# A change to a kernel

A Trainium2 kernel in raw Bass. Each change is traced through the code before it is run; then its result is given, and at the end why.

## The inputs

From the reference program:

~~~python
D_MODEL = 1024
BATCH = 1
SEQ = 256
DEPTH = 2
HEAD_DIM = 64
A_HEADS = 8
A_KV_HEADS = 2
A_GROUP = A_HEADS // A_KV_HEADS
A_WINDOW = 128
A_BLOCK = 128
A_BAND_BLOCKS = 3
B_HEADS = 8
GRID_W = 64
B_MAX_ROWS = 8
B_WIN_C = 16
B_QBLOCK_C = 16
B_KBAND_C = 32
FFN_HIDDEN = -(-8 * D_MODEL // (3 * 256)) * 256
ROPE_THETA = 10000.0
EPS = 1e-6
NEG = -1e30
A_Q_W = A_HEADS * HEAD_DIM
A_KV_W = A_KV_HEADS * HEAD_DIM
B_W = B_HEADS * HEAD_DIM
IN_WIDTHS = [A_Q_W, A_KV_W, A_KV_W, B_W, B_W, B_W, D_MODEL, D_MODEL]
IN_COLS = sum(IN_WIDTHS)
IN_SPLITS = np.cumsum(IN_WIDTHS)[:-1].tolist()
N_HEADS_A = 8
HEAD_DIM_A = 64
D_A = N_HEADS_A * HEAD_DIM_A
ATTN_PATTERNS = ((128, 1), (512, 4), (2048, 16))
ATTN_BLOCK = 128
NUM_BUCKETS = 32
MAX_DISTANCE = 2048
N_HEADS_M = 4
HEAD_DIM_M = 128
D_M = N_HEADS_M * HEAD_DIM_M
CONV_K = 4
MLSTM_CHUNK = 128
P_IN = 3 * D_A + 2 * D_M
D_FF = 2816
N_EXPERTS = 8
TOP_K = 2
D_FF_E = 3584
N_DENSE = (DEPTH + 1) // 2
N_MOE = DEPTH // 2
def setup_inputs(seed=0):
    out = dict(first_inputs(seed))
    for name, value in second_inputs(seed + 1).items():
        if name != "x":
            out[name + "_2"] = value
    return out
def setup_inputs(seed=0):
    import zlib
    import numpy as np
    out = dict(_drawn_inputs(seed))
    spreads = {}
    factors = {'attn_norm_g': 7.415,
     'q_norm_a': 8.0,
     'k_norm_a': 8.0,
     'sink_a': 8.0,
     'q_norm_b': 8.0,
     'k_norm_b': 8.0,
     'rel_bias_b': 2.836,
     'rel_bias_2': 3.507,
     'b_gate_2': 8.0,
     'conv_b_2': 8.0,
     'm_norm_g_2': 25.453,
     'router_b_2': 8.0}
    for name, (base, spread) in spreads.items():
        noise = np.random.default_rng([zlib.crc32(name.encode()), seed]).standard_normal(out[name].shape)
        drawn = base * np.exp(spread * noise) if base else spread * noise
        out[name] = __import__('jax').numpy.asarray(drawn.astype(out[name].dtype))
    for name, factor in factors.items():
        out[name] = (out[name] * factor).astype(out[name].dtype)
    return out
~~~

## The kernel

This version passes the check below. Parts that the changes do not touch are left out, as marked.

~~~python
import concourse.bass as bass
from concourse import mybir
from contextlib import ExitStack
import math
import numpy as np
NEG = -1e30
EPS = 1e-6
LN_EPS = 1e-5
ALPHA = 4.0 ** 0.25
NRAW = 3
NSET = 3
SLOT = 2048
# ... lines 13 to 112 left out
    def mark(self, *key):
        self.n += self.step
        self.value[key] = self.n
        return self.sem, self.step
    def at(self, *key):
        return self.sem, self.value[key] if self.counted else self.value.get(key, 0)
# ... lines 119 to 123 left out
        self.number, self.at, self.uses, self.emptied = {}, 0, [0] * 8, []
    def again(self):
        self.at, self.uses = 0, [0] * 8
# ... lines 127 to 154 left out
    def wait_ge(self, sem, value):
        return self
# ... lines 157 to 159 left out
    def wait_ge(self, sem, value):
        if self.passed.get(id(sem), 0) < value:
            self.passed[id(sem)] = value
            self.q.wait_ge(sem, value)
# ... lines 164 to 181 left out
        self.source, at = [], 0
# ... lines 183 to 194 left out
        self.place, self.before, self.turn = [], [], []
# ... lines 196 to 211 left out
def program(nc, x_d, pos_d, ws_d, vec_d, row_d, ln_d, rel_d, relb_d, rw_d, cst_d, one_d, lnc_d, out_d):
# ... lines 213 to 215 left out
    AX = mybir.AxisListType
# ... lines 217 to 219 left out
    with ctx:
# ... lines 221 to 227 left out
        X = sb("X", 2048)
        h_at = (nc.sbuf_base + 31) // 32 * 32
        HH, HL = sb("HH", 2048, f32r), sb("HL", 2048, f32r)
# ... lines 231 to 244 left out
        def at(name, offset, n, dt=f32):
            assert offset + n <= 22016
            return nc.alloc_sbuf_tensor_at(name, [128, n], dt, offset=arena_at + 4 * offset)
        U = at("U", 0, 7168)
        GT = at("GT", 7168, 4096)
        LB = [at("L0", 11264, 2048), at("L1", 13312, 2048)]
        PT = at("PT", 15360, 2048)
# ... lines 252 to 286 left out
        both = [(n + str(t), c) for t in range(2) for n, c in
                (("ss", 2), ("ms", 1), ("rs", 1), ("st", 12), ("ag", 2), ("ve", 1), ("rv", 1))]
        sm = shelf(0, both + [("F", 2)])
        sm.update(shelf(48, [(n + a + str(t), c) for t in range(2) for a, h in (("a", 10), ("b", 16))
                             for n, c in (("hss", h), ("hms", h), ("hrs", h))]
                        + [(n + a + str(t), 8) for t in range(2) for a in "ab" for n in ("mx", "nm", "su", "es", "rz")]))
        sm.update(shelf(48, [(n + "c" + str(t), 8) for t in range(2) for n in ("mx", "nm", "su", "rz")]
# ... lines 294 to 299 left out
        XV = X[:, :].rearrange("p (t n) -> p t n", t=2)
        HV = tuple(h[:, :].rearrange("p (k n) -> p k n", k=8) for h in (HH, HL))
# ... lines 302 to 305 left out
        bias_at = arena_at + 4 * 22016
        OA = [[v[:, :].rearrange("p (k n) -> p k n", k=4) for v in pair] for pair in (
# ... lines 308 to 314 stand in the diff
        flipped = CST[:, C_JJ:C_JJ + 128]
        KD = LB[0]
# ... lines 317 to 320 left out
        IFT = PT[:, 1024:1280]
# ... lines 322 to 328 left out
        def signal(name, step=1):
            signals.append(Signal(ctx.enter_context(nc.semaphore("s_" + name)), step))
            return signals[-1]
        landed = {n: ctx.enter_context(nc.semaphore("s_" + n)) for n in raws}
        x_in, cst_in, small_in = [signal(f"x{t}_in", 16) for t in range(2)], signal("cst_in", 16), signal("small_in", 16)
        ident_in, zeroed = signal("ident_in", 16), signal("zeroed")
        g_first, g_in, ln_in, bias_in = signal("g_first", 16), signal("g_in", 16), signal("ln_in", 16), signal("bias_in", 16)
        rel_in, masked = signal("rel_in", 16), signal("masked")
        scr_out, final_out = signal("scr_out", 16), signal("final_out", 16)
        hi, lo, used = signal("hi"), signal("lo"), signal("used")
        part = signal("part")
        square, mean, root, normed = signal("square"), signal("mean"), signal("root"), signal("normed")
        power = signal("power")
# ... lines 342 to 347 stand in the diff
        merged, mixed = signal("merged"), signal("mixed")
        conved, tanhed, xc = signal("conved"), signal("tanhed"), signal("xc")
        zed, forget, forget_exp, decay, inputs, forgets = (
            signal(n) for n in ("zed", "forget", "forget_exp", "decay", "inputs", "forgets"))
        guard_in, guard, weighed, quotient, ostat, oroot, onorm, turned = (
            signal(n) for n in ("guard_in", "guard", "weighed", "quotient", "ostat", "oroot", "onorm", "turned"))
        step, last_step = signal("step"), signal("last_step")
        router_split, gap, gap_exp, gate_done, chosen, tokens_in = (
            signal(n) for n in ("router_split", "gap", "gap_exp", "gate_done", "chosen", "tokens_in"))
        flag, select, selr, yhi, ydone = (signal(n) for n in ("flag", "select", "selr", "yhi", "ydone"))
# ... lines 358 to 362 left out
        T, A, V, G, S = (Engine(q) for q in (nc.tensor, nc.scalar, nc.vector, nc.gpsimd, nc.sync))
# ... lines 364 to 373 left out
        def t_turn_x(b, t):
            src = LB[0][:, 1024 * t:1024 * t + 1024] if b < 4 else XV[:, t, :]
            T.wait_ge(*ident_in.at())
            for c4 in range(2):
# ... lines 378 to 382 left out
                for c in range(4):
                    a = 512 * c4 + 128 * c
                    ins = T.q.transpose(room[:, 128 * c:128 * c + 128], src[:, a:a + 128], ident)
# ... lines 386 to 394 left out
        def t_first_products(s, b, n, keys, between, third):
            def ready(k, t):
                return out("h", b, t, k // 4)
            for t in range(2):
                room = groups.take(T, *keys[t])
                ins = t_rows(room, s, t, HV, ready, n, 0, 4)
                if t == 1:
                    ins.then_inc(*used.mark(s))
                t_rows(room, s + 1, t, HV, ready, n, 4, 4).then_inc(*groups.fill(*keys[t]))
# ... lines 404 to 408 left out
        def t_tokens(s, lhs, ready, n, keys):
            step_k = 8 if n <= 256 else 4
            rooms = {}
            for i, k0 in enumerate(range(0, 8, step_k)):
                for t, key in enumerate(keys):
# ... lines 414 to 418 left out
                    elif t == len(keys) - 1:
                        ins.then_inc(*used.mark(s + i))
                t_free(s + i, full(*keys[-1]) if k0 + step_k == 8 else used.at(s + i))
        def t_features(s, kt, cols, width, sides, keys):
            w = weights(s, kt, cols, width)
            for side, key in zip(sides, keys):
                room = groups.take(T, *key)
                for j, (a, c, rhs, ready) in enumerate(side):
# ... lines 427 to 434 left out
        def t_gate(l, j, parts=(0, 1)):
# ... lines 436 to 438 left out
            for a in parts:
                for k in range(8):
# ... lines 441 to 443 left out
                    ins = t_mm3(room[:, 256 * a:256 * a + 256], [v[:, k, a, :] for v in w],
                                [v[:, k, :] for v in HV], k == 0, k == 7)
# ... lines 446 to 448 left out
        def t_mix(l):
            def ready_a(k):
# ... lines 451 to 462 stand in the diff
                        t_weights(s, k)
                        for mark in ready(k):
# ... lines 465 to 470 left out
        def t_down(s, src, ready, kts, name, i, tiles, after_first=None, tail=None, between=()):
            rooms = {}
            def rows(t, s_, k, k0, halves=(0, 1)):
                w = weights(s_, 2, 1, 1024)
                for h in halves:
# ... lines 476 to 479 left out
                    ins = t_mm3(rooms[t, h][:, :], [v[:, k, 128 * t:128 * t + 128] for v in src],
# ... lines 481 to 522 left out
        def t_swiglu(s, lhs, ready, chunks, tiles, i, between=(), first=None):
# ... lines 524 to 533 left out
            for c, (c0, c1) in enumerate(chunks):
                n = c1 - c0
                if first and c == 0:
# ... lines 537 to 544 left out
                    for t in range(2):
                        t_rows(rooms[t], s + 3, t, HV, ready, n, 4, 4).then_inc(*groups.fill("gu", i, 0, t))
# ... lines 547 to 584 left out
        def t_outputs(l, a, t, kts, v, ready, backwards=False):
            room = groups.take(T, "to", l, a, t)
            for c in range(4):
                for i in range(kts):
                    T.wait_ge(*ready(i))
                    for p in range(2):
                        n = (2 * c + p) * kts + i
                        T.wait_ge(*out("pt", l, a, t, n // 4))
                        weights_t = PT[:, 128 * n:128 * n + 128]
# ... lines 594 to 605 left out
        def t_fold(l, name, n, src, ready, backwards=False):
            if backwards:
                T.wait_ge(*cst_in.at())
            for c2 in range(n // 256):
                room = groups.take(T, "fold", l, name, c2)
                for c in (2 * c2, 2 * c2 + 1):
                    for t in range(2):
                        for mark in ready(t):
                            T.wait_ge(*mark)
                        a = 256 * (c % 2) + 128 * t
                        dst, cols = room[:, a:a + 128], src(t)[:, 128 * c:128 * c + 128]
                        ins = t_mm(dst, cols, flipped, True, True) if backwards else T.q.transpose(dst, cols, ident)
                ins.then_inc(*groups.fill("fold", l, name, c2))
        def t_flip(l, src, j, n, ready):
            T.wait_ge(*cst_in.at())
            T.wait_ge(*ready)
            for c in range(n // 512):
                room = groups.take(T, "flip", l, c)
                t_mm(room[:, :], j, src[:, 512 * c:512 * c + 512], True, True).then_inc(*groups.fill("flip", l, c))
        def t_normed(l):
            return lambda k, t: out("h", 2 * l, t, k // 4)
        def t_block_one(l):
            s = BASE[l]
            def kva(t, ready):
                room = groups.take(T, "kva", l, t)
                t_rows(room, s + KVA, t, HV, ready, 256, 0, 8).then_inc(*groups.fill("kva", l, t))
            t_first_products(s + QA, 2 * l, 512, [("qa", l, t) for t in range(2)], lambda: t_turn_x(2 * l, 1), kva)
            t_free(s + KVA, full("kva", l, 1))
            if l == 0:
                room = groups.take(T, "table")
                T.wait_ge(*small_in.at())
                t_mm(room[0:8, 0:384], PT[0:32, 384:392], PT[0:32, 0:384], True, True).then_inc(*groups.fill("table"))
            t_tokens(s + QB, HV, t_normed(l), 512, [("qb", l, t) for t in range(2)])
            t_tokens(s + KB, HV, t_normed(l), 512, [("kb", l, t) for t in range(2)])
            t_tokens(s + VB, HV, t_normed(l), 512, [("vb", l, t) for t in range(2)])
            t_fold(l, "qa", 512, lambda t: QAT[t][:, 0:512], lambda t: [roped.at(l, t, 0)])
            t_fold(l, "ka", 256, lambda t: KD[:, 256 * t:256 * t + 256], lambda t: [roped.at(l, t, 2)])
# ... lines 643 to 648 left out
            def ready_a(h):
                return [out("fold", l, "qa", h // 4), out("fold", l, "ka", 0)]
            t_gate(l, 0)
            t_scores(l, "a", 0, q_a, k_a, 256, ready_a)
# ... lines 653 to 660 stand in the diff
            def k_b(h):
                a = 2560 + 256 * (h // 2)
                return QT[64 * (h % 2):64 * (h % 2) + 64, a:a + 256]
            def ready_b(h):
                return [out("fold", l, "qb", h // 4), out("fold", l, "kb", h // 4)]
            def v_a(h, i):
                return QAT[i][:, 640 + 64 * (h // 4):704 + 64 * (h // 4)]
            def v_b(h, i):
                return QBT[i][:, 1024 + 64 * h:1088 + 64 * h]
# ... lines 670 to 674 left out
            t_scores(l, "b", 0, q_b, k_b, 256, ready_b)
# ... lines 676 to 678 left out
            t_scores(l, "b", 1, q_b, k_b, 256, ready_b)
# ... lines 680 to 690 left out
        def t_feed_forward(l, s_hidden, s_down):
            turn = t_swiglu(s_hidden, HV, lambda k, t: out("h", 2 * l + 1, t, k // 4), F_CHUNKS, 2, l,
# ... lines 693 to 695 left out
        def t_block_two(l):
            s = BASE[l]
            def pair(c):
                return [[(0, c_, HV, lambda k: [out("h", 2 * l, t, k // 4) for t in range(2)]) for c_ in range(2)]]
# ... lines 700 to 738 left out
            def heads(name, w, src, ready):
# ... lines 740 to 892 left out
        def t_warm():
            T.wait_ge(*zeroed.at())
            for _ in range(5):
                t_mm(banks[7][:, :], PT[:, 1024:1152], PT[:, 1024:1536], True, True)
# ... lines 897 to 922 left out
        def a_part(dst, src, *key):
            A.wait_ge(*full(*key))
            A.q.activation(dst, src, ACT.Copy, scale=1.0).then_inc(*part.mark(*key))
        def a_turn_x(b, t):
            for c4 in range(2):
                a_part(HV[0][:, 4 * c4:4 * c4 + 4, 128 * t:128 * t + 128],
                       groups.bank("h", b, t, c4)[:, :].rearrange("p (c n) -> p c n", c=4), "h", b, t, c4)
        def a_turn_o(l, a, t, dst):
            a_part(dst[0][:, :, 128 * t:128 * t + 128],
                   groups.bank("to", l, a, t)[:, :].rearrange("p (c n) -> p c n", c=4), "to", l, a, t)
        def a_square(b, t):
            if b < 4:
                for h in range(2):
# ... lines 936 to 939 left out
                    A.q.activation(LB[1][:, 512 * h:512 * h + 512], XV[:, t, 512 * h:512 * h + 512], ACT.Square,
                                   accum_out=sm[f"ss{t}"][:, h:h + 1]).then_inc(*square.mark(b, t, h))
        def a_head_square(l, a, t):
            heads = 10 if a == "a" else 16
            src = QAT[t][:, 0:640] if a == "a" else QBT[t][:, 0:1024]
            for key in (("qa", l, t), ("kva", l, t)) if a == "a" else (("qb", l, t), ("kb", l, t)):
# ... lines 946 to 954 stand in the diff
            if l < 2:
                A.q.activation(GT[:, 512 * j:512 * j + 512], room[:, :], ACT.Tanh,
# ... lines 957 to 963 left out
        def a_exps(l, a, t, n, sinks=False):
            L = LB[t]
            nm, su = sm[f"nm{a}{t}"], sm[f"su{a}{t}"]
            A.wait_ge(*top.at(l, a, t))
            for h in range(8):
                A.q.activation(L[:, 256 * h:256 * h + n], L[:, 256 * h:256 * h + n], ACT.Exp, bias=nm[:, h:h + 1],
                               accum_out=su[:, h:h + 1]).then_inc(*raised.mark(l, a, t, h))
                if sinks and h == 0:
                    es = sm[f"es{a}{t}"]
                    A.wait_ge(*sinks_in.at(l, t))
                    A.q.activation(es, es, ACT.Exp).then_inc(*sink_exp.mark(l, t))
        def a_turn_p(l, a, t, heads, kts):
            for c in range(0, heads * kts // 4, 2):
                if a == "a" and t == 0:
                    A.wait_ge(*hsum.at(l, "b", 1))
                a_copy(PT[:, 512 * c:512 * c + 512], ("pt", l, a, t, c), 512)
# ... lines 980 to 989 left out
        def a_gain_load(b):
# ... lines 991 to 995 left out
            elif b == 2:
# ... lines 997 to 999 left out
            elif b in (5, 6, 7):
# ... lines 1001 to 1065 left out
        def a_block_one(l):
# ... lines 1067 to 1069 left out
            a_copy(QAT[0][:, 0:512], ("qa", l, 0), 512)
            a_copy(QAT[0][:, 512:768], ("kva", l, 0), 256)
            a_hi(s + KVA + 2)
            if l == 0:
# ... lines 1074 to 1078 left out
                A.q.dma_start(scr, PT[0:8, 512:896]).then_inc(*scr_out.mark())
# ... lines 1080 to 1082 left out
            a_copy(QBT[0][:, 0:512], ("qb", l, 0), 512)
# ... lines 1084 to 1087 left out
            a_copy(QBT[0][:, 512:1024], ("kb", l, 0), 512)
            a_hi(s + VB + 2)
            a_hi(s + VB + 3)
            a_copy(QBT[0][:, 1024:1536], ("vb", l, 0), 512)
# ... lines 1092 to 1105 left out
            a_copy(QT[:, 1536:2048], ("fold", l, "qb", 0), 512, BV[2 * l])
            a_copy(QT[:, 2560:3072], ("fold", l, "kb", 0), 512, BV[2 * l + 1])
            a_turn_p(l, "a", 0, 8, 2)
            a_hi(gate_slot(l, 5))
            a_gate(l, 3)
            a_turn_o(l, "a", 0, OA[0])
            a_turn_p(l, "a", 1, 8, 2)
# ... lines 1113 to 1115 left out
            a_turn_o(l, "a", 1, OA[0])
            a_hi(gate_slot(l, 7))
            a_exps(l, "b", 1, 256)
            a_gate(l, 5)
# ... lines 1120 to 1130 stand in the diff
            a_down(s + OUT, 4, 2 * l + 1)
            a_feed_forward(l, s + HID, s + DOWN)
        def a_conv(l, h):
# ... lines 1134 to 1136 left out
        def a_block_two(l):
# ... lines 1138 to 1158 left out
                               scale=0.5).then_inc(*groups.empty("z", l, c))
            a_exps(l, "c", 1, 256)
            a_hi(gate_slot(l, 2))
# ... lines 1162 to 1170 stand in the diff
            a_gate(l, 2)
            a_conv(l, 3)
            a_turn_o(l, "c", 1, OA[1])
# ... lines 1174 to 1181 left out
            A.q.activation(sm["ab"], sm["ab"], ACT.Exp, scale=-1.0).then_inc(*forget_exp.mark(l, 0))
            A.wait_ge(*forget_exp.at(l, 0))
            A.q.activation(sm["lg"], sm["ab"], ACT.Ln, bias=1.0).then_inc(*forget_exp.mark(l, 1))
            a_hi(gate_slot(l, 6))
            a_gate(l, 4)
            for t in range(2):
                n, L = 128 * (t + 1), LB[t]
                A.wait_ge(*top.at(l, "m", t))
                for h in range(4):
                    A.q.activation(L[:, 256 * h:256 * h + n], L[:, 256 * h:256 * h + n], ACT.Exp,
                                   bias=sm[f"nmm{t}"][:, h:h + 1]).then_inc(*raised.mark(l, "m", t, h))
                A.wait_ge(*guard_in.at(l, t))
                A.q.activation(sm[f"gdm{t}"], sm[f"gdm{t}"], ACT.Exp).then_inc(*guard.mark(l, t))
# ... lines 1195 to 1197 left out
            a_turn_p(l, "m", 0, 4, 1)
            a_hi(s + BR)
            a_turn_p(l, "m", 1, 4, 2)
            a_gate(l, 6)
            a_hi(s + BR + 1)
# ... lines 1203 to 1209 stand in the diff
            a_mix(l)
            a_gain_load(2 * l + 1)
            a_down(s + OUT2, 4, 2 * l + 1)
# ... lines 1213 to 1225 left out
        def a_gates():
            for t in range(2):
                A.wait_ge(*gap.at(t))
                A.q.activation(sm[f"d{t}"], sm[f"d{t}"], ACT.Exp).then_inc(*gap_exp.mark(t))
# ... lines 1230 to 1236 left out
        def a_experts(page):
# ... lines 1238 to 1242 left out
            for e in range(8 * page, 8 * page + 8):
# ... lines 1244 to 1248 left out
                elif e % 8 < 7:
# ... lines 1250 to 1296 left out
        def v_rest(dst, src, *key):
            V.wait_ge(*part.at(*key))
            V.q.tensor_tensor(dst[1], src, dst[0].bitcast(f32), ALU.subtract).then_inc(*groups.empty(*key))
# ... lines 1300 to 1303 left out
        def v_turn_o(l, a, t, dst):
            v_rest([d[:, :, 128 * t:128 * t + 128] for d in dst],
                   groups.bank("to", l, a, t)[:, :].rearrange("p (c n) -> p c n", c=4), "to", l, a, t)
        def v_layer_norm(b, t, gb, half):
            st, ag, ve, rs = (sm[f"{n}{t}"] for n in ("st", "ag", "ve", "rv"))
# ... lines 1309 to 1325 left out
        def v_norm(b, t, half):
            if b < 4:
                hv = LB[0][:, 1024 * t:1024 * t + 1024]
                ss, ms = sm[f"ss{t}"], sm[f"ms{t}"]
# ... lines 1330 to 1336 left out
                V.q.tensor_scalar(ms, ss[:, 0:1], 1.0 / 1024, EPS, ALU.mult, ALU.add).then_inc(*step.mark())
                V.wait_ge(*step.now())
                V.wait_ge(*square.at(b, t, 1))
                V.q.scalar_tensor_tensor(ms, ss[:, 1:2], 1.0 / 1024, ms, ALU.mult, ALU.add).then_inc(*mean.mark(b, t))
# ... lines 1341 to 1349 left out
        def v_scale_x(name, l):
# ... lines 1351 to 1360 left out
            V.q.tensor_scalar(X[:, :], X[:, :], ALPHA, None, ALU.mult).then_inc(*scaled.mark(name, l))
# ... lines 1362 to 1428 left out
        def v_rope_tables():
            F, ang = sm["F"], TRIG[:, 0:64]
# ... lines 1431 to 1448 left out
            for j, quarter in enumerate((0.0, 0.25)):
                K = LB[1][:, 64 * j:64 * j + 64]
                R = LB[1][:, 128 + 64 * j:192 + 64 * j]
# ... lines 1452 to 1457 left out
                src = ang
                for c in pieces:
                    V.q.scalar_tensor_tensor(R, K, -c, src, ALU.mult, ALU.add).then_inc(*step.mark())
                    V.wait_ge(*step.now())
                    src = R
# ... lines 1463 to 1465 left out
                V.q.tensor_scalar(R, R, 3.1415925, -3.1415925, ALU.min, ALU.max).then_inc(*angle.mark(j))
        def v_head_sum(l, a, t):
# ... lines 1468 to 1485 stand in the diff
            V.wait_ge(*hnormed.at(l, "a", t))
            V.wait_ge(*turns.at(l, t, 1, 1))
            for w, (h0, h1) in enumerate(((0, 8), (8, 10))):
                n = h1 - h0
                cg = CS[:, 256 * t + 128 * w:256 * t + 128 * w + 64]
                V.q.tensor_tensor(ROOM[t][:, 64 * h0:64 * h1].rearrange("p (h d) -> p h d", h=n),
                                  QAT[t][:, 64 * h0:64 * h1].rearrange("p (h d) -> p h d", h=n),
                                  cg[:, None, :].to_broadcast([128, n, 64]), ALU.mult).then_inc(*cosine.mark(l, t, w))
        def v_rope(l, t):
# ... lines 1495 to 1499 left out
            V.q.tensor_tensor(QAT[t][:, 0:512].rearrange("p (h d) -> p h d", h=8), q1, q2,
# ... lines 1501 to 1505 left out
        def v_scores(l, a, t, n, bias, sinks=None):
            L = LB[t]
            mx, nm = (sm[f"{x}{a}{t}"] for x in ("mx", "nm"))
# ... lines 1509 to 1520 left out
            if sinks is not None:
                V.wait_ge(*top.at(l, a, t))
                V.q.tensor_tensor(sm[f"es{a}{t}"], sinks, nm, ALU.add).then_inc(*sinks_in.mark(l, t))
        def v_even(l, a, t, n):
            su, rz = (sm[f"{x}{a}{t}"] for x in ("su", "rz"))
            for r in range(2):
                own = slice(4 * r, 4 * r + 4)
                P = LB[t][:, 1024 * r:1024 * r + 1024].rearrange("p (h n) -> p h n", h=4)[:, :, 0:n]
                V.wait_ge(*raised.at(l, a, t, 4 * r + 3))
                if a == "a":
                    V.wait_ge(*sink_exp.at(l, t))
                    V.q.tensor_tensor(su[:, own], su[:, own], sm[f"es{a}{t}"][:, own], ALU.add).then_inc(*step.mark())
                    V.wait_ge(*step.now())
                V.q.reciprocal(rz[:, own], su[:, own]).then_inc(*step.mark())
                V.wait_ge(*step.now())
                V.q.tensor_tensor(P, P, rz[:, own][:, :, None].to_broadcast([128, 4, n]),
                                  ALU.mult).then_inc(*evened.mark(l, a, t, r))
        def v_turn_p(l, a, t, heads, kts):
            for c in range(1, heads * kts // 4, 2):
                v_copy(PT[:, 512 * c:512 * c + 512], ("pt", l, a, t, c), 512)
# ... lines 1541 to 1563 left out
        def v_block_one(l):
# ... lines 1565 to 1568 left out
            v_copy(QAT[1][:, 0:512], ("qa", l, 1), 512)
            v_lo(s + KVA + 2)
            v_copy(QAT[1][:, 512:768], ("kva", l, 1), 256)
            if l == 0:
                v_rope_tables()
                V.wait_ge(*full("table"))
                V.q.tensor_tensor(PT[0:8, 512:896], groups.bank("table")[0:8, 0:384], PT[0:8, 512:896],
                                  ALU.add).then_inc(*groups.empty("table"))
            v_lo(s + QB + 2)
            v_lo(s + QB + 3)
            v_copy(QBT[1][:, 0:512], ("qb", l, 1), 512)
            for t in range(2):
# ... lines 1581 to 1587 stand in the diff
            for t in range(2):
                v_rope(l, t)
            v_lo(s + VB + 2)
            v_lo(s + VB + 3)
            v_copy(QBT[1][:, 1024:1536], ("vb", l, 1), 512)
            V.wait_ge(*rel_in.at(l))
            V.wait_ge(*cst_in.at())
            for c in range(6):
                ins = V.q.tensor_tensor(BIAS[:, 512 * c:512 * c + 512].rearrange("p (a k) -> p a k", k=64),
                                        REL[:, :].rearrange("p (a k) -> p a k", k=127)[:, 8 * c:8 * c + 8, 0:64],
                                        CST[:, None, C_MB:C_MB + 64].to_broadcast([128, 8, 64]), ALU.add)
# ... lines 1599 to 1602 left out
            sinks = ROW[:, 256 + 8 * l:264 + 8 * l]
            def bias_a(t):
                return lambda h: CST[:, C_MA + 256 * t:C_MA + 256 * t + 256]
# ... lines 1606 to 1613 stand in the diff
            v_even(l, "a", 0, 256)
            v_gate(l, 2)
            V.wait_ge(*gain.at("qk", 2 * l))
            v_copy(QT[:, 2048:2560], ("fold", l, "qb", 1), 512, BV[2 * l])
            v_copy(QT[:, 3072:3584], ("fold", l, "kb", 1), 512, BV[2 * l + 1])
            v_turn_p(l, "a", 0, 8, 2)
            v_even(l, "a", 1, 256)
            v_gate(l, 3)
            v_turn_o(l, "a", 0, OA[0])
            V.wait_ge(*masked.at(l))
            v_scores(l, "b", 0, 256, bias_b(0))
            v_turn_p(l, "a", 1, 8, 2)
            v_gate(l, 4)
# ... lines 1627 to 1640 stand in the diff
            v_feed_forward(l, s + HID, s + DOWN)
        def v_conv(l, h):
            c, xm = XC[:, 256 * h:256 * h + 256], XM[:, 256 * h:256 * h + 256]
# ... lines 1644 to 1654 left out
        def v_block_two(l):
# ... lines 1656 to 1668 left out
                V.wait_ge(*out("flip", 2, 2))
                V.wait_ge(*out("flip", 2, 3))
            v_scores(l, "c", 0, 128, lambda h: BIAS[:, 256 * h + 128:256 * h + 256])
# ... lines 1672 to 1690 stand in the diff
            v_conv(l, 3)
            v_turn_o(l, "c", 1, OA[1])
            v_scale_x("wo", l)
# ... lines 1694 to 1700 left out
            ab, lg, FLV, FNV = (sm[n].rearrange("p (t n) -> p t n", t=2) for n in ("ab", "lg", "FL", "FN"))
# ... lines 1702 to 1705 left out
            V.q.tensor_tensor(IF, groups.bank("ift", l)[:, 0:16].rearrange("p (t n) -> p t n", t=2),
                              ROW[:, None, 272 + 8 * (l - 2):280 + 8 * (l - 2)].to_broadcast([128, 2, 8]),
# ... lines 1708 to 1717 left out
            for t in range(2):
                n, L = 128 * (t + 1), LB[t]
                mx, nm, gd, nq, rq = (sm[f"{x}m{t}"] for x in ("mx", "nm", "gd", "nq", "rq"))
                for h in range(4):
# ... lines 1722 to 1727 left out
                    elif t == 1 and h % 2:
# ... lines 1729 to 1752 left out
            for t in range(2):
                st, ag, ve, rs = (sm[f"{x}m{t}"] for x in ("st", "ag", "ve", "rv"))
# ... lines 1755 to 1757 left out
                V.q.tensor_tensor(o.rearrange("p (h d) -> p h d", h=4),
                                  groups.bank("pv", l, "m", t)[:, :].rearrange("p (h d) -> p h d", h=4),
                                  sm[f"rqm{t}"][:, :, None].to_broadcast([128, 4, 128]),
# ... lines 1761 to 1772 left out
                if t == 0:
                    v_turn_p(l, "m", 1, 4, 2)
                V.wait_ge(*oroot.at(l, t))
                for h in range(4):
                    ins = V.q.tensor_scalar(o[:, 128 * h:128 * h + 128], o[:, 128 * h:128 * h + 128],
                                            ag[:, 2 * h:2 * h + 1], rs[:, h:h + 1], ALU.subtract, ALU.mult)
# ... lines 1779 to 1787 left out
                        vec("m_g", 4 * (l - 2) + h), ZT[:, 256 * h + 128 * t:256 * h + 128 * t + 128],
                        ALU.mult, ALU.mult)
                ins.then_inc(*groups.empty("to", l, "m", t))
# ... lines 1791 to 1798 stand in the diff
            v_down(s + OUT2, 4, 2 * l + 1, "wo", l, 0.5)
            if l == 2:
                v_feed_forward(l, s + HID2, s + DOWN2)
        def v_chosen(t):
            logit, rank = sm[f"lo{t}"], sm[f"rk{t}"]
# ... lines 1804 to 1809 left out
            other, own = logit[:, None, :].to_broadcast([128, 8, 8]), logit[:, :, None].to_broadcast([128, 8, 8])
# ... lines 1811 to 1818 left out
            V.q.tensor_reduce(rank, more, AX.X, ALU.add).then_inc(*step.mark())
            V.wait_ge(*step.now())
            V.q.tensor_scalar(sm["se"][:, 8 * t:8 * t + 8], rank, 2.0, None, ALU.is_lt).then_inc(*chosen.mark(t))
# ... lines 1822 to 1825 left out
        def v_router():
            iota = CST[:, C_IOTA:C_IOTA + 8]
            V.q.tensor_tensor(EARLIER[:, :].rearrange("p (e j) -> p e j", e=8), iota[:, None, :].to_broadcast([128, 8, 8]),
                              iota[:, :, None].to_broadcast([128, 8, 8]), ALU.is_gt).then_inc(*step.mark())
# ... lines 1830 to 1836 left out
            V.q.tensor_tensor(POS, groups.bank("pos")[:, 0:16], sm["se"], ALU.mult).then_inc(*groups.empty("pos"))
# ... lines 1838 to 1846 left out
        def v_gates():
            se, most = sm["se"], sm["most"]
            for t in range(2):
                logit, d, v1, a1 = (sm[f"{n}{t}"] for n in ("lo", "d", "v1", "a1"))
                V.q.tensor_reduce(v1, logit, AX.X, ALU.max).then_inc(*step.mark())
# ... lines 1852 to 1854 left out
            V.q.tensor_reduce(most, groups.bank("most")[:, 0:8], AX.X, ALU.max).then_inc(*groups.empty("most"))
            V.wait_ge(*out("most"))
            V.q.tensor_scalar(FLAG[:, :], most, 128.0, None, ALU.is_gt).then_inc(*flag.mark())
        def v_gates_end():
            for t in range(2):
                d, a1 = (sm[f"{n}{t}"] for n in ("d", "a1"))
                V.wait_ge(*gap_exp.at(t))
                V.q.tensor_tensor(d, d, sm["se"][:, 8 * t:8 * t + 8], ALU.mult).then_inc(*step.mark())
                V.wait_ge(*step.now())
                V.q.tensor_reduce(a1, d, AX.X, ALU.add).then_inc(*step.mark())
# ... lines 1865 to 1912 left out
        def vector_front():
            V.q.memset(PT[:, 1024:1536], 0.0).then_inc(*zeroed.mark())
# ... lines 1915 to 1937 left out
        def g_power(o, x):
            G.wait_ge(*power.at())
            return G.q.tensor_tensor(o, x, PW[:, 0:x.shape[1]], ALU.pow)
        def g_norm(b):
            for t in range(2):
                G.wait_ge(*mean.at(b, t))
                o, x = ("rs", "ms") if b < 4 else ("rv", "ve")
                g_power(sm[f"{o}{t}"], sm[f"{x}{t}"]).then_inc(*root.mark(b, t))
        def g_turns(l):
            for j in range(2):
                G.wait_ge(*trig.at(j))
            G.wait_ge(*small_in.at())
            for t in range(2):
                for w in range(2):
                    g = ROW[:, 128 * l + 64 * w:128 * l + 64 * w + 64]
                    base = 256 * t + 128 * w
                    for hf in range(2):
                        a = base + 32 * hf
                        G.q.tensor_tensor(CS[:, a:a + 32], TRIG[:, 128 + 32 * t:160 + 32 * t],
                                          g[:, 32 * hf:32 * hf + 32], ALU.mult)
                        a = base + 64 + 32 * hf
                        ins = G.q.tensor_tensor(CS[:, a:a + 32], TRIG[:, 64 + 32 * t:96 + 32 * t],
                                                g[:, 32 - 32 * hf:64 - 32 * hf], ALU.mult)
                        if hf == 0:
                            ins.then_inc(*turns.mark(l, t, w, "sine"))
                            G.wait_ge(*turns.at(l, t, w, "sine"))
                            ins = G.q.tensor_scalar(CS[:, a:a + 32], CS[:, a:a + 32], -1.0, None, ALU.mult)
                        ins.then_inc(*turns.mark(l, t, w, hf))
        def g_head_norm(l, a, t):
            G.wait_ge(*hmean.at(l, a, t))
            g_power(sm[f"hrs{a}{t}"], sm[f"hms{a}{t}"]).then_inc(*hroot.mark(l, a, t))
        def g_sines(l, t):
            if t == 1:
                G.wait_ge(*out("h", 2 * l, 1, 1))
            G.wait_ge(*hnormed.at(l, "a", t))
            G.wait_ge(*turns.at(l, t, 1, 1))
            for w, (h0, h1) in enumerate(((0, 8), (8, 10))):
                n = h1 - h0
                xq = QAT[t][:, 64 * h0:64 * h1].rearrange("p (h d) -> p h d", h=n)
                t2 = ROOM[t][:, 640 + 64 * h0:640 + 64 * h1].rearrange("p (h d) -> p h d", h=n)
                sg = CS[:, 256 * t + 128 * w + 64:256 * t + 128 * w + 128]
                for hf in range(2):
                    G.q.tensor_tensor(t2[:, :, 32 * hf:32 * hf + 32], xq[:, :, 32 - 32 * hf:64 - 32 * hf],
                                      sg[:, None, 32 * hf:32 * hf + 32].to_broadcast([128, n, 32]),
                                      ALU.mult).then_inc(*sine.mark(l, t, w, hf))
        def pool_front():
            g_norm(0)
            G.wait_ge(*small_in.at())
            for i in (0, 2):
                G.q.tensor_scalar(BV[i], BV[i], 0.125, None, ALU.mult).then_inc(*gain.mark("qk", i))
            for l in range(2):
                g_turns(l)
                for t in range(2):
                    g_head_norm(l, "a", t)
                for t in range(2):
# ... lines 1993 to 1998 stand in the diff
            b_gate = VECS[:, VEC["b_gate"]:VEC["b_gate"] + 32]
            G.q.tensor_scalar(b_gate, b_gate, 0.5, None, ALU.mult).then_inc(*gain.mark("gate"))
            for l in (2, 3):
                for t in range(2):
                    G.wait_ge(*ostat.at(l, t))
                    g_power(sm[f"rvm{t}"], sm[f"vem{t}"]).then_inc(*oroot.mark(l, t))
# ... lines 2005 to 2007 left out
        def s_slot(n):
# ... lines 2009 to 2014 left out
            if r.startswith("more"):
                if n < BASE[1] + HID:
                    S.wait_ge(*full("to", 0 if n < BASE[1] + 2 else 1, "b", 1))
                elif n < BASE[2] + 2:
# ... lines 2019 to 2021 left out
            elif r.startswith("once"):
                S.wait_ge(*normed.at(7, 1, 1))
            elif r.startswith("spare"):
# ... lines 2025 to 2028 left out
        def sync_front():
# ... lines 2030 to 2040 left out
            S.q.dma_start(PT[0:32, 0:384], one_d).then_inc(*small_in.mark())
            S.q.dma_start(PT[0:32, 384:392], rel_d).then_inc(*small_in.mark())
            S.q.dma_start(PT[0:8, 512:896], lnc_d).then_inc(*small_in.mark())
# ... lines 2044 to 2096 left out
        before = [dict(e.passed) for e in engines]
# ... lines 2098 to 2146 left out
~~~

## The check

Each version is built for the chip and then run in the instruction-level simulator with its race detector on. The run must end, and the outputs must be finite and agree with the reference within bounds. A version can fail by a data race, a semaphore race, a deadlock, NaN or inf, wrong values, a read of memory that it has not written, or a refusal by the build. The simulator fills memory that was never written with NaN and refuses most reads of bytes that still belong to an earlier tile. The race detector takes semaphore waits and drains, with what follows from them, as order. Queue order serves between TensorE's matmuls and transposes, except in the row-tile case below; on another engine it does not order a compute instruction's write after an earlier compute instruction's read, whatever the distance. It also counts as data races, when nothing orders them, two engines on one PSUM bank and 32-partition quadrant, reads included; two matmuls from different row tiles of one tiling mode into one bank and quadrant; and two Pool instructions in which different Q7 cores both read or both write the same 16 partitions, the cores being counted from each operand's start partition. A wait on an engine's compute instruction covers its earlier compute instructions. Most reads of SBUF or PSUM bytes last written under another tensor's name are refused, padding included.

## Change 1, to the kernel above

~~~diff
--- before.py
+++ after.py
@@ -308,7 +308,9 @@
             (at("OAH0", 4608, 1024, f32r), at("OAL0", 5632, 1024, f32r)),
             (nc.alloc_sbuf_tensor_at("OAH1", [128, 1024], f32r, offset=bias_at + 4 * 2048),
              at("OAL1", 20992, 1024, f32r)))]
-        OB = [v[:, 4:8, :] for v in HV]
+        OB = [[v[:, :].rearrange("p (k n) -> p k n", k=4)
+               for v in (at("OBH", 11264, 1024, f32r), at("OBL", 12288, 1024, f32r))],
+              [v[:, 4:8, :] for v in HV]]
         QAT = [U[:, 768 * t:768 * t + 768] for t in range(2)]
         QBT = [U[:, 1536 + 1536 * t:3072 + 1536 * t] for t in range(2)]
         REL = at("REL", 4608, 48 * 127)
@@ -342,6 +344,7 @@
         scaled = signal("scaled")
         angle, trig, turns, gain = signal("angle"), signal("trig"), signal("turns"), signal("gain")
         hsquare, hsum, hmean, hroot, hnormed = (signal(n) for n in ("hsquare", "hsum", "hmean", "hroot", "hnormed"))
+        bnormed = signal("bnormed")
         cosine, sine, roped = signal("cosine"), signal("sine"), signal("roped")
         table = signal("table")
         top, raised, sinks_in, sink_exp, evened = (signal(n) for n in ("top", "raised", "sinks_in", "sink_exp", "evened"))
@@ -451,12 +454,12 @@
                 return [out("to", l, "a" if l < 2 else "c", t) for t in range(2)]
             def ready_b(k):
                 return [out("to", l, "b", t) if l < 2 else turned.at(l, t) for t in range(2)]
-            sides = ((0, OA[l // 2], ready_a), (1, OB, ready_b))
+            sides = ((0, OA[l // 2], ready_a), (1, OB[l // 2], ready_b))
             for j in range(4):
                 s = first_slot(l, MIX if l < 2 else BR) + j
                 w = weights(s, 4, 2, 256)
                 rooms = [groups.take(T, "mix", l, j, c) for c in range(2)]
-                order = [(c, side) for side in sides for c in range(2)] if j == 0 else [
+                order = [(c, side) for side in sides for c in range(2)] if j == 0 and l >= 2 else [
                     (c, side) for c in range(2) for side in sides]
                 for c, (a, rhs, ready) in order:
                     for k in range(4):
@@ -653,8 +656,8 @@
             t_gate(l, 1)
             t_scores(l, "a", 1, q_a, k_a, 256, ready_a)
             t_gate(l, 2)
-            t_fold(l, "qb", 512, lambda t: QBT[t][:, 0:512], lambda t: [hnormed.at(l, "b", t)], True)
-            t_fold(l, "kb", 512, lambda t: QBT[t][:, 512:1024], lambda t: [hnormed.at(l, "b", t)])
+            t_fold(l, "qb", 512, lambda t: QBT[t][:, 0:512], lambda t: [bnormed.at(l, t)], True)
+            t_fold(l, "kb", 512, lambda t: QBT[t][:, 512:1024], lambda t: [bnormed.at(l, t)])
             def q_b(h, t):
                 a = 1536 + 256 * (h // 2) + 128 * t
                 return QT[64 * (h % 2):64 * (h % 2) + 64, a:a + 128]
@@ -946,9 +949,9 @@
                 A.wait_ge(*out(*key))
             if l == 0 and a == "a" and t == 0:
                 A.wait_ge(*scr_out.at())
-            elif t == 1 or a == "b":
-                A.wait_ge(*(hsum.at(l, a, 0) if t == 1 else hsum.at(l, "a", 1)))
-            A.q.activation(PT[:, 0:64 * heads], src, ACT.Square).then_inc(*hsquare.mark(l, a, t))
+            elif a == "b":
+                A.wait_ge(*hsum.at(l, "a", t))
+            A.q.activation(PT[:, 1024 * t:1024 * t + 64 * heads], src, ACT.Square).then_inc(*hsquare.mark(l, a, t))
         def a_gate(l, j):
             room = groups.bank("gate", l, j)
             A.wait_ge(*full("gate", l, j))
@@ -1120,11 +1123,11 @@
             a_turn_p(l, "b", 0, 8, 2)
             a_hi(s + MIX)
             a_turn_p(l, "b", 1, 8, 2)
+            a_turn_o(l, "b", 0, OB[0])
             a_gate(l, 6)
             a_hi(s + MIX + 1)
+            a_turn_o(l, "b", 1, OB[0])
             a_gate(l, 7)
-            for t in range(2):
-                a_turn_o(l, "b", t, OB)
             a_hi(s + MIX + 2)
             a_mix(l)
             a_gain_load(2 * l + 1)
@@ -1162,9 +1165,9 @@
             a_gate(l, 0)
             a_conv(l, 0)
             a_hi(gate_slot(l, 3))
+            a_turn_p(l, "c", 0, 8, 1)
             a_gate(l, 1)
             a_conv(l, 1)
-            a_turn_p(l, "c", 0, 8, 1)
             a_conv(l, 2)
             a_turn_o(l, "c", 0, OA[1])
             a_turn_p(l, "c", 1, 8, 2)
@@ -1203,7 +1206,7 @@
             a_gate(l, 7)
             for t in range(2):
                 A.wait_ge(*out("to", l, "m", t))
-                A.q.activation(OB[0][:, :, 128 * t:128 * t + 128],
+                A.q.activation(OB[1][0][:, :, 128 * t:128 * t + 128],
                                O2[:, 512 * t:512 * t + 512].rearrange("p (c n) -> p c n", c=4), ACT.Copy,
                                scale=1.0).then_inc(*part.mark("om", l, t))
             a_hi(s + BR + 2)
@@ -1468,18 +1471,15 @@
             heads = 10 if a == "a" else 16
             ss, ms = (sm[f"{n}{a}{t}"] for n in ("hss", "hms"))
             V.wait_ge(*hsquare.at(l, a, t))
-            V.q.tensor_reduce(ss, PT[:, 0:64 * heads].rearrange("p (h d) -> p h d", h=heads), AX.X,
+            V.q.tensor_reduce(ss, PT[:, 1024 * t:1024 * t + 64 * heads].rearrange("p (h d) -> p h d", h=heads), AX.X,
                               ALU.add).then_inc(*hsum.mark(l, a, t))
             V.wait_ge(*hsum.at(l, a, t))
             V.q.tensor_scalar(ms, ss, 1.0 / 64, EPS, ALU.mult, ALU.add).then_inc(*hmean.mark(l, a, t))
-        def v_head_norm(l, a, t):
-            heads = 10 if a == "a" else 16
-            view = QAT[t][:, 0:640] if a == "a" else QBT[t][:, 0:1024]
-            rs = sm[f"hrs{a}{t}"]
-            V.wait_ge(*hroot.at(l, a, t))
-            vv = view.rearrange("p (h d) -> p h d", h=heads)
-            V.q.tensor_tensor(vv, vv, rs[:, :, None].to_broadcast([128, heads, 64]),
-                              ALU.mult).then_inc(*hnormed.mark(l, a, t))
+        def v_head_norm(l, t):
+            vv = QAT[t][:, 0:640].rearrange("p (h d) -> p h d", h=10)
+            V.wait_ge(*hroot.at(l, "a", t))
+            V.q.tensor_tensor(vv, vv, sm[f"hrsa{t}"][:, :, None].to_broadcast([128, 10, 64]),
+                              ALU.mult).then_inc(*hnormed.mark(l, "a", t))
         def v_cosines(l, t):
             if t == 1:
                 V.wait_ge(*out("h", 2 * l, 1, 1))
@@ -1581,7 +1581,7 @@
                 v_head_sum(l, "a", t)
             v_lo(s + KB + 2)
             for t in range(2):
-                v_head_norm(l, "a", t)
+                v_head_norm(l, t)
                 v_cosines(l, t)
             v_lo(s + KB + 3)
             v_copy(QBT[1][:, 512:1024], ("kb", l, 1), 512)
@@ -1606,8 +1606,6 @@
             def bias_b(t):
                 return lambda h: BIAS[:, 384 * h + 128 - 128 * t:384 * h + 384 - 128 * t]
             v_scores(l, "a", 0, 256, bias_a(0), sinks)
-            for t in range(2):
-                v_head_norm(l, "b", t)
             v_gate(l, 0)
             v_gate(l, 1)
             v_scores(l, "a", 1, 256, bias_a(1), sinks)
@@ -1627,14 +1625,14 @@
             v_turn_o(l, "a", 1, OA[0])
             v_scores(l, "b", 1, 256, bias_b(1))
             v_even(l, "b", 0, 256)
+            v_even(l, "b", 1, 256)
+            v_turn_p(l, "b", 0, 8, 2)
             v_gate(l, 5)
-            v_turn_p(l, "b", 0, 8, 2)
             v_gate(l, 6)
-            v_even(l, "b", 1, 256)
             v_turn_p(l, "b", 1, 8, 2)
+            v_turn_o(l, "b", 0, OB[0])
             v_gate(l, 7)
-            for t in range(2):
-                v_turn_o(l, "b", t, OB)
+            v_turn_o(l, "b", 1, OB[0])
             v_lo(s + MIX + 2)
             v_mix(l)
             v_down(s + OUT, 4, 2 * l + 1, "wo", l, 0.5)
@@ -1672,19 +1670,19 @@
             v_lo(s + XM2 + 2)
             v_lo(s + XM2 + 3)
             v_copy(XM[:, 512:1024], ("xm", l, 1), 512)
+            v_even(l, "c", 0, 128)
             for c in range(2):
                 v_lo(s + Z2 + c + 2)
                 V.wait_ge(*out("z", l, c))
                 z = ZT[:, 512 * c:512 * c + 512]
                 V.q.tensor_scalar(z, z, 1.0, 0.5, ALU.add, ALU.mult).then_inc(*zed.mark(l, c))
             v_scores(l, "c", 1, 256, lambda h: BIAS[:, 256 * h:256 * h + 256])
-            v_even(l, "c", 0, 128)
+            v_even(l, "c", 1, 256)
             v_gate(l, 0)
             v_conv(l, 0)
+            v_turn_p(l, "c", 0, 8, 1)
             v_gate(l, 1)
-            v_even(l, "c", 1, 256)
             v_conv(l, 1)
-            v_turn_p(l, "c", 0, 8, 1)
             v_conv(l, 2)
             v_turn_o(l, "c", 0, OA[1])
             v_turn_p(l, "c", 1, 8, 2)
@@ -1791,8 +1789,8 @@
             for t in range(2):
                 o = O2[:, 512 * t:512 * t + 512]
                 V.wait_ge(*part.at("om", l, t))
-                V.q.tensor_tensor(OB[1][:, :, 128 * t:128 * t + 128], o.rearrange("p (c n) -> p c n", c=4),
-                                  OB[0][:, :, 128 * t:128 * t + 128].bitcast(f32),
+                V.q.tensor_tensor(OB[1][1][:, :, 128 * t:128 * t + 128], o.rearrange("p (c n) -> p c n", c=4),
+                                  OB[1][0][:, :, 128 * t:128 * t + 128].bitcast(f32),
                                   ALU.subtract).then_inc(*turned.mark(l, t))
             v_lo(s + BR + 2)
             v_mix(l)
@@ -1993,6 +1991,10 @@
                     g_sines(l, t)
                 for t in range(2):
                     g_head_norm(l, "b", t)
+                    G.wait_ge(*hroot.at(l, "b", t))
+                    vv = QBT[t][:, 0:1024].rearrange("p (h d) -> p h d", h=16)
+                    G.q.tensor_tensor(vv, vv, sm[f"hrsb{t}"][:, :, None].to_broadcast([128, 16, 64]),
+                                      ALU.mult).then_inc(*bnormed.mark(l, t))
                 g_norm(2 * l + 1)
                 if l == 0:
                     g_norm(2)
~~~

### Trace

1. The main hunks, in order.
 - OB becomes a pair. OB[0] is two new f32r tensors, OBH at arena columns 11264..12288 and OBL at 12288..13312. OB[1] is the old HV[:, 4:8, :].
 - A new signal, bnormed.
 - t_mix takes OB[l // 2], and the interleaved order for j == 0 remains only for l >= 2.
 - The qb and kb folds wait on bnormed(l, t).
 - a_head_square writes PT from column 1024·t. The t == 1 wait on hsum(l, a, 0) goes; "b" waits on hsum(l, "a", t).
 - ScalarE in block one: a_turn_o(b, 0) moves before gate 6 and a_turn_o(b, 1) before gate 7.
 - ScalarE in block two: turn_p(c, 0) moves before gate 1; the om copy is renamed to OB[1].
 - v_head_sum reads PT from 1024·t; v_head_norm covers "a" only, and the "b" calls go.
 - Pool gains a wait on hroot and an in-place multiply on QBT[t].

2. Legality and space of OBH and OBL. 12288 + 1024 = 13312 <= 22016, so the assert in at() holds. Each is 1024 columns viewed as (4, 256). L0 covers 11264..13312 exactly, so both alias LB[0] and nothing else printed (GT ends at 11264, L1 starts at 13312). No new space is taken.

3. Does anything still read L0 when a_turn_o(b, 0) writes OBH? Scores b, t=0 live in LB[0]. `A.wait_ge(*full(*key))` waits for ("to", l, "b", 0). t_outputs waits `out("pt", l, a, t, n // 4)` for all 16 blocks, so every transposition out of LB[0] has already finished and been copied to PT. VectorE's normalisation in LB[0] precedes those transposes through evened. KD, the earlier tenant, was folded before scores a. OBL is written by v_rest after part, which follows the same full. Closed.

4. Who writes OB[0] under its own name? Two a_turn_o calls fill [:, :, 0:128] and [:, :, 128:256] of OBH. v_rest reads `dst[0].bitcast(f32)` of the same tensor and fills OBL. T waits out("to", l, "b", t), which v_rest marks through groups.empty. All 1024 columns of both are written before the mix reads them.

5. When does L0 get its next writer? v_norm(2l+1) uses hv = LB[0]. Its input is X after the OUT products, which need the mixed result, hence the last mix matmul. The Trainium skill's TensorE page says matmuls complete in program order, so the mix reads of OB are over. Could a "more" weight slot lie in L0, since s_slot waits only for full("to", l, "b", 1)? The raw addresses are left out. v_norm fills both halves of LB[0] soon after that point, so nothing printed places one there.

6. t_mix order for l < 2. At j = 0 it now equals the order of j = 1..3: c0 side a, c0 side b, c1 side a, c1 side b. T only waits for side b earlier, and neither ready mark depends on mix products. Closed.

7. PT halves. l=0, "a": t=0 writes 0:640, t=1 writes 1024:1664. The warm matmuls read PT[:, 1024:1536]; does A overwrite them early? A waits out("qa", 0, 1), whose products follow the warm-up on TensorE in program order, and the memset was waited on by T through zeroed. The scr_out wait, which guards 512:896, still sits on t=0, and A's queue stops there first.
 "b": t=0 writes 0:1024 after hsum(l, "a", 0), the reader of 0:640. t=1 writes 1024:2048 after hsum(l, "a", 1), the reader of 1024:1664. The a t=1 and b t=0 ranges are disjoint, so the dropped wait guarded nothing left.

8. End of the squares. a_turn_p(a, 0) waits hsum(l, "b", 1), which covers VectorE's earlier sums, so both halves are free. VectorE's own PT writes come after it waited hsum(l, a, t) itself. For l=1, the PT readers of l=0 are TensorE's outputs, before qa of l=1. Closed.

9. Pool multiply. Inputs are QBT[t] columns 0:1024 and hrsb, all SBUF fp32 from partition 0, so PSUM is not involved and each core keeps its own 16 partitions. Pool waits hmean(l, "b", t), which follows hsum, then hsquare, and a_head_square waits for qb and kb to be copied out. Both the copies and A's read are therefore done. The pow result is guarded by `G.wait_ge(*hroot.at(l, "b", t))`. The vb copy writes 1024:1536, which is disjoint.

10. Is hrsb rewritten at l=1 while Pool still reads it at l=0? Pool's l=1 pow follows hmean(1, "b", t), behind the copies of TensorE's kb products. TensorE had earlier waited on bnormed(0, t). Ordered. hmsb and the later aliases at shelf 48 follow the same chain. The marks for hnormed "b" vanish; the printed readers of hnormed (v_cosines, g_sines, the folds) no longer use "b".

11. Block one as a possible cycle. If V stopped at v_gate(6) until A's gate 6, A would first be in a_turn_p(b, 1), then a_turn_o(b, 0). Could T place outputs b, 0 behind pt b, 1, whose chunks 1 and 3 V empties only after gate 6? PT is 2048 wide and b fills all 16 blocks for each t. v_turn_p writes PT waiting only for its pt group, so race freedom of the passing version already needs outputs b, 0 ahead of those transposes. full("to", l, "b", 0) thus arrives without V's later work. For a_turn_o(b, 1), A has done gate 6 and V does turn_p(b, 1) before gate 7, so the outputs can be formed. No cycle here.

12. v_even(b, 1) before turn_p(b, 0) waits raised, which a_exps(b, 1) gives before A's gate 5. V's turn_p(b, 0) before gate 5 needs T to reach pt b, 0 without something inside v_gate(5). T's lines there and the body of v_gate are left out. a_hi(gate_slot(l, 7)) stands before a_gate(5), a preparation two gates ahead, which suggests that what T needs at that point was made by earlier gates.

13. v_even(c, 0) now stands before v_lo(Z2 + c + 2), so V waits there for a_exps(c, 0); its place against A's z activations is left out. The printed end of that stretch is z, then a_exps(c, 1), and v_scores(c, 0) precedes the xm copy, which fits an early a_exps(c, 0). v_even(c, 1) waits on a_exps(c, 1), which A issues before gate 0. turn_p(c, 0) moves ahead of gate 1 on both engines alike; its two pt groups need evened c, 0, now earlier. Its PT columns 0:1024 stay clear of IFT at 1024:1280.

14. Weighing. No printed line gives a race, a stale read or an illegal operand. The riskiest new access is OBH over LB[0], closed by full("to", l, "b", 0). What remains is a possible deadlock through TensorE's unseen order in steps 12 and 13, which no printed line supports. The forecast is a pass.

Verdict before the run: it passes the check (chance of passing: 75 in 100).

### Result

The version passed the check.

## Why change 1 passed

A near version deadlocked:

~~~text
DeadlockException: Deadlock detected!
simulate(): machine quiescent with 58 timeline(s) still parked — deadlock:
  core 0 I-14179: parked on SemWait { wait: SyncWait { sync_type: semaphore, id: 190, ant_name: Some("s_full5"), wait_mode: sem_ge_imm, wait_value: Some(4), wait_reg: None }, receive_overhead_ns: 8 }
  core 0 I-17493: parked on SemWait { wait: SyncWait { sync_type: semaphore, id: 191, ant_name: Some("s_full6"), wait_mode: sem_ge_imm, wait_value: Some(4), wait_reg: None }, receive_overhead_ns: 7 }
[cut]
~~~

From that version to this one:

~~~diff
--- before.py
+++ after.py
@@ -345,4 +345,5 @@
         angle, trig, turns, gain = signal("angle"), signal("trig"), signal("turns"), signal("gain")
         hsquare, hsum, hmean, hroot, hnormed = (signal(n) for n in ("hsquare", "hsum", "hmean", "hroot", "hnormed"))
+        bnormed = signal("bnormed")
         cosine, sine, roped = signal("cosine"), signal("sine"), signal("roped")
         table = signal("table")
@@ -656,6 +657,6 @@
             t_scores(l, "a", 1, q_a, k_a, 256, ready_a)
             t_gate(l, 2)
-            t_fold(l, "qb", 512, lambda t: QBT[t][:, 0:512], lambda t: [hnormed.at(l, "b", t)], True)
-            t_fold(l, "kb", 512, lambda t: QBT[t][:, 512:1024], lambda t: [hnormed.at(l, "b", t)])
+            t_fold(l, "qb", 512, lambda t: QBT[t][:, 0:512], lambda t: [bnormed.at(l, t)], True)
+            t_fold(l, "kb", 512, lambda t: QBT[t][:, 512:1024], lambda t: [bnormed.at(l, t)])
             def q_b(h, t):
                 a = 1536 + 256 * (h // 2) + 128 * t
@@ -1994,5 +1995,5 @@
                     vv = QBT[t][:, 0:1024].rearrange("p (h d) -> p h d", h=16)
                     G.q.tensor_tensor(vv, vv, sm[f"hrsb{t}"][:, :, None].to_broadcast([128, 16, 64]),
-                                      ALU.mult).then_inc(*hnormed.mark(l, "b", t))
+                                      ALU.mult).then_inc(*bnormed.mark(l, t))
                 g_norm(2 * l + 1)
                 if l == 0:
~~~

The easiest break was moving the "b" head normalisation from VectorE to Pool while keeping its signal. In the code, `mark` does `self.n += self.step` and stores that total for the key. Each wait is therefore an absolute count, numbered in the order the builder emits marks.

The near version let Pool do `hnormed.mark(l, "b", t)` while VectorE still marked `hnormed` for "a". The emission order of the engines is not printed, but a whole-engine order fails either way.
- If VectorE is numbered first, "a" takes 1 to 4 for l = 0 and 1, and "b" takes 5 to 8. The first layer's folds need 5 and 6, but only 4 increments can arrive before the second layer, which is behind those folds in TensorE's stream.
- If Pool is numbered first, "a" of l = 0 needs 5 and 6, while Pool's `g_sines` waits for "a" before any "b" mark.

That circular wait fits the quiescent machine. The parked waits on `s_full5` and `s_full6` are likely downstream; the cut message does not name `hnormed`.

`bnormed = signal("bnormed")` keeps it right. Pool alone marks it, as 1 to 4, in its own execution order, and the folds wait on those values. The printed `hnormed` marks then remain VectorE's alone. The pass is a simulator result and leaves the chip not run.

The trace in hindsight. The forecast was right, but its deciding check was missing. Step 10 noted that the `hnormed` "b" marks vanish, yet no step asked why a second signal is needed or counted its marks.

Step 10 is loosely worded where it lists "readers of hnormed (v_cosines, g_sines, the folds)". Its conclusion that no printed reader uses `hnormed` "b" holds, but `v_cosines` and `g_sines` never used "b", and after the change no printed fold reads `hnormed`; the b folds read `bnormed` and the qa fold reads `roped`.

Steps 11, 12 and 13 rested on left-out TensorE order and gate bodies, and step 5 on left-out slot addresses. The pass settles those doubts for the simulator: no deadlock and no detected race.

To carry over. When work that marks a counted signal moves to another engine, number that signal's marks in emission order and check that increments can arrive in that order; a signal per marking engine kept it right here.
